# A change to a kernel

A Trainium2 kernel in raw Bass for eight cores. Each change is traced through the code before it is run; then its result is given, and at the end why.

## The inputs

From the reference program:

~~~python
D_MODEL = 1024
BATCH = 4
SEQ = 8192
DEPTH = 1
ATTN_HEADS = 8
HEAD_DIM = 64
ATTN_QK_WIDTH = ATTN_HEADS * 2 * HEAD_DIM
ATTN_V_WIDTH = ATTN_HEADS * 2 * HEAD_DIM
ATTN_WIDTH = ATTN_V_WIDTH
CONV_WIDTH = D_MODEL
CONV_K = 3
N_BRANCHES = 2
NUM_BUCKETS = 32
MAX_DISTANCE = 128
Q_BLOCK = 128
DEEPNORM_ALPHA = (2.0 * DEPTH) ** 0.25
DEEPNORM_BETA = (8.0 * DEPTH) ** -0.25
LN_EPS = 1e-5
RMS_EPS = 1e-5
NEG_INF = -1e30
IN_WIDTHS = [ATTN_QK_WIDTH, ATTN_QK_WIDTH, ATTN_V_WIDTH, ATTN_WIDTH,
             CONV_WIDTH, CONV_WIDTH, CONV_WIDTH, CONV_WIDTH]
IN_SPLITS = [int(s) for s in np.cumsum(IN_WIDTHS)[:-1]]
IN_TOTAL = int(sum(IN_WIDTHS))
kernel_name = "hybrid_diffattn_shortconv_gated_merge"
def setup_inputs(seed: int = 0) -> dict:
    key = jax.random.key(seed)
    ks = jax.random.split(key, 24)
    f32 = jnp.float32
    d = D_MODEL
    x = jax.random.normal(ks[0], (BATCH, SEQ, d), f32)
    c = jax.random.normal(ks[1], (BATCH, d), f32)
    w_ada = jax.random.normal(ks[2], (DEPTH, d, 3 * d), f32) * (d ** -0.5) * 0.1
    b_ada = jax.random.normal(ks[3], (DEPTH, 3 * d), f32) * 0.02
    col_scale = [1.0, 1.0, DEEPNORM_BETA, 1.0, 1.0, 1.0, DEEPNORM_BETA, 1.0]
    pieces = [jax.random.normal(kk, (DEPTH, d, wdt), f32) * (d ** -0.5) * sc
              for kk, wdt, sc in zip(jax.random.split(ks[4], len(IN_WIDTHS)), IN_WIDTHS, col_scale)]
    w_in = jnp.concatenate(pieces, axis=-1)
    lambda_q1 = jax.random.normal(ks[5], (DEPTH, HEAD_DIM), f32) * 0.1
    lambda_k1 = jax.random.normal(ks[6], (DEPTH, HEAD_DIM), f32) * 0.1
    lambda_q2 = jax.random.normal(ks[7], (DEPTH, HEAD_DIM), f32) * 0.1
    lambda_k2 = jax.random.normal(ks[8], (DEPTH, HEAD_DIM), f32) * 0.1
    subln_gain = 1.0 + 0.02 * jax.random.normal(ks[9], (DEPTH, 2 * HEAD_DIM), f32)
    rel_bias = jax.random.normal(ks[10], (NUM_BUCKETS, ATTN_HEADS), f32) * 0.3
    conv_w = jax.random.normal(ks[11], (DEPTH, CONV_K, CONV_WIDTH), f32) * (CONV_K ** -0.5)
    w_branch = jax.random.normal(ks[12], (DEPTH, N_BRANCHES, ATTN_WIDTH, d), f32) * (ATTN_WIDTH ** -0.5) * DEEPNORM_BETA
    w_gate = jax.random.normal(ks[13], (DEPTH, d, N_BRANCHES * d), f32) * (d ** -0.5)
    b_gate = jax.random.normal(ks[14], (DEPTH, N_BRANCHES * d), f32) * 0.1
    w_out = jax.random.normal(ks[15], (DEPTH, d, d), f32) * (d ** -0.5) * DEEPNORM_BETA
    ln_gain = 1.0 + 0.02 * jax.random.normal(ks[16], (DEPTH, d), f32)
    ln_bias = 0.02 * jax.random.normal(ks[17], (DEPTH, d), f32)
    return {"x": x, "c": c, "w_ada": w_ada, "b_ada": b_ada, "w_in": w_in,
            "lambda_q1": lambda_q1, "lambda_k1": lambda_k1, "lambda_q2": lambda_q2, "lambda_k2": lambda_k2,
            "subln_gain": subln_gain, "rel_bias": rel_bias, "conv_w": conv_w, "w_branch": w_branch,
            "w_gate": w_gate, "b_gate": b_gate, "w_out": w_out, "ln_gain": ln_gain, "ln_bias": ln_bias}
~~~

## The kernel

This version passes the check below. Parts that the changes do not touch are left out, as marked.

~~~python
import math
from contextlib import ExitStack
import numpy as np
import concourse.bass as bass
import concourse.mybir as mybir
from concourse.bass_utils import run_bass_kernel_spmd
F32 = mybir.dt.float32
BF16 = mybir.dt.bfloat16
ALU = mybir.AluOpType
AF = mybir.ActivationFunctionType
AX = mybir.AxisListType
D = 1024
S = 8192
NCORES = 8
LN_EPS = 1e-5
RMS_EPS = 1e-5
LAMBDA_INIT = 0.8 - 0.6 * math.exp(0.0)
ALPHA = 2.0 ** 0.25
NF = 512
class _Op:
    __slots__ = ("eng", "fn", "dma", "deps", "need", "sem", "val", "prev", "idx")
class Sched:
    NP = 12
    def __init__(self, nc, es):
        self.nc = nc
        self.es = es
        self.sem = {}
        self.cnt = {}
# ... lines 29 to 33 left out
        self.waited = {}
        self.ops = []
        self.n = 0
        self.fam = {}
        self.alias = {}
        self.touched = set()
    @staticmethod
    def family(k):
        return (k if isinstance(k, str) else k[0]).rstrip("0123456789")
    def add(self, eng, fn, reads=(), writes=(), dma=False):
        op = _Op()
        op.eng, op.fn, op.dma = eng, fn, dma
        op.need, op.sem, op.val, op.prev = False, None, None, 0
        op.idx = self.n
        self.n += 1
        cand = []
        wset = set(writes)
        for k in reads:
            if k in wset:
                continue
            w = self.lastw.get(k)
            if w is not None:
                cand.append(w)
        for k in wset:
            w = self.lastw.get(k)
            if w is not None:
                cand.append(w)
            cand.extend(self.readers.get(k, ()))
        for k in list(reads) + list(wset):
            if k in self.touched:
                continue
            self.touched.add(k)
            f = self.family(k)
            self.fam.setdefault(f, []).append(k)
            for g in self.alias.get(f, ()):
                for k2 in self.fam.get(g, ()):
                    w = self.lastw.get(k2)
                    if w is not None:
                        cand.append(w)
                    cand.extend(self.readers.get(k2, ()))
        latest = {}
        deps = []
        seen = set()
        for d in cand:
            if id(d) in seen:
                continue
            seen.add(id(d))
            if d.dma:
                deps.append(d)
                continue
            if d.eng == "pe" and eng == "pe" and not dma:
                continue
            cur = latest.get(d.eng)
            if cur is None or d.idx > cur.idx:
                latest[d.eng] = d
        for d in latest.values():
            d.need = True
            deps.append(d)
        op.deps = deps
        for k in wset:
            self.lastw[k] = op
            self.readers[k] = []
        for k in reads:
            if k not in wset:
                self.readers.setdefault(k, []).append(op)
        self.ops.append(op)
        return op
    def dma(self, eng, out, in_, reads=(), writes=()):
        return self.add(eng, lambda e: e.dma_start(out=out, in_=in_), reads, writes, dma=True)
    def _pool(self, q):
        if q not in self.dpool:
            self.dpool[q] = [self.es.enter_context(self.nc.semaphore(f"d_{q}_{i}")) for i in range(self.NP)]
            self.dval[q] = [0] * self.NP
            self.dcnt[q] = 0
        return self.dpool[q]
    def run(self):
        nc = self.nc
        ops, self.ops = self.ops, []
        for op in ops:
            if op.dma:
                pool = self._pool(op.eng)
                i = self.dcnt[op.eng]
                self.dcnt[op.eng] += 1
                slot = i % self.NP
                op.sem = pool[slot]
                op.prev = self.dval[op.eng][slot]
                self.dval[op.eng][slot] += 16
                op.val = self.dval[op.eng][slot]
            elif op.need:
                if op.eng not in self.sem:
                    self.sem[op.eng] = self.es.enter_context(nc.semaphore(f"s_{op.eng}"))
                    self.cnt[op.eng] = 0
                self.cnt[op.eng] += 1
                op.sem = self.sem[op.eng]
# ... lines 128 to 132 left out
        def mk(e):
            def body(eng):
                waited = sched.waited.setdefault(e, {})
                for op in by.get(e, ()):
                    w = {}
# ... lines 138 to 147 left out
                    for k, (sem, val) in w.items():
                        if waited.get(k, 0) < val:
                            eng.wait_ge(sem, val)
                            waited[k] = val
                    ins = op.fn(eng)
# ... lines 153 to 156 left out
                if e in sched.dpool:
                    for slot, sem in enumerate(sched.dpool[e]):
                        v = sched.dval[e][slot]
                        k = id(sem)
                        if v > 0 and waited.get(k, 0) < v:
                            eng.wait_ge(sem, v)
                            waited[k] = v
            return body
# ... lines 165 to 170 left out
class Mem:
    def __init__(self, nc, sc):
        self.nc, self.sc = nc, sc
        self.cur = 0
        self.dead = []
    class Scope:
        def __init__(self, mem):
            self.mem = mem
        def __enter__(self):
            self.es = ExitStack()
            self.base = self.mem.cur
            self.live = []
            return self
        def __exit__(self, *a):
            self.mem.dead += self.live
            self.mem.cur = self.base
            self.es.close()
        def __call__(self, name, shape, dt=F32):
# ... lines 189 to 200 left out
            return self.es.enter_context(m.nc.sbuf_tensor(name, list(shape), dt))
    def scope(self):
        return Mem.Scope(self)
def MM(out, lhsT, rhs, start=True, stop=True):
    return lambda e: e.matmul(out, lhsT, rhs, start=start, stop=stop)
def TR(out, in_, idn):
    return lambda e: e.transpose(out, in_, idn)
def ACTV(out, in_, func, bias=None, scale=None):
    kw = {}
    if bias is not None:
        kw["bias"] = bias
    if scale is not None:
        kw["scale"] = scale
    return lambda e: e.activation(out, in_, func, **kw)
def TT(out, in0, in1, op):
    return lambda e: e.tensor_tensor(out, in0, in1, op)
def TS(out, in0, s1, s2, op0, op1=None):
    if op1 is None:
        return lambda e: e.tensor_scalar(out, in0, s1, None, op0)
    return lambda e: e.tensor_scalar(out, in0, s1, s2, op0, op1)
def STT(out, in0, scalar, in1, op0, op1):
    return lambda e: e.scalar_tensor_tensor(out, in0, scalar, in1, op0, op1)
def CP(out, in_):
    return lambda e: e.tensor_copy(out, in_)
def MSET(out, v):
    return lambda e: e.memset(out, v)
def build_nc():
    nc = bass.Bass("TRN2", target_bir_lowering=False)
    def din(name, shape, dt=F32):
        return nc.dram_tensor(name, list(shape), dt, kind="ExternalInput").ap()
# ... lines 231 to 253 left out
    out = nc.dram_tensor("out", [4096, D], F32, kind="ExternalOutput").ap()
    skind = "Internal"
    kT_scr = nc.dram_tensor("kT_scr", [8, 128, S], BF16, kind=skind).ap()
    v_scr = nc.dram_tensor("v_scr", [8, 128, 64, 130], BF16, kind=skind).ap()
    qT_scr = nc.dram_tensor("qT_scr", [8, 128, 4096], BF16, kind=skind).ap()
    uT_scr = nc.dram_tensor("uT_scr", [8, 128, 8, 512], BF16, kind=skind).ap()
    o_scr = nc.dram_tensor("o_scr", [4096, D], BF16, kind=skind).ap()
    ya_scr = nc.dram_tensor("ya_scr", [8, 128, 8, 512], BF16, kind=skind).ap()
    yc_scr = nc.dram_tensor("yc_scr", [8, 128, 8, 512], BF16, kind=skind).ap()
    fp_scr_t = nc.dram_tensor("fp_scr", [8, NF], F32, kind=skind)
    fp_scr = fp_scr_t.ap()
    with ExitStack() as es:
        sc = Sched(nc, es)
        mem = Mem(nc, sc)
        PS = [es.enter_context(nc.psum_tensor(f"ps{i}", [128, 1024], F32)) for i in range(4)]
        PSB = [p.bitcast(BF16) for p in PS]
        def bk(i, h=None):
            if h is None:
                return [("ps", i, 0), ("ps", i, 1)]
            return [("ps", i, h)]
        def pv(b, n=512):
            return PS[b[0]][:, b[1] * 512: b[1] * 512 + n]
        psrot = [4]
        def next_bank():
            i = psrot[0] % 8
            psrot[0] += 1
            return (i // 2, i % 2)
        ev = [0]
        def evac(out_ap, in_ap, reads, writes, scale=None, bias=None):
            ev[0] += 1
            if ev[0] % 2 == 0:
                if scale is None:
                    sc.add("dve", CP(out_ap, in_ap), reads=reads, writes=writes)
                elif bias is None:
                    sc.add("dve", TS(out_ap, in_ap, scale, None, ALU.mult), reads=reads, writes=writes)
                else:
                    sc.add("dve", TS(out_ap, in_ap, scale, bias, ALU.mult, ALU.add), reads=reads, writes=writes)
            else:
                if scale is None:
                    sc.add("act", ACTV(out_ap, in_ap, AF.Copy), reads=reads, writes=writes)
                elif bias is None:
                    sc.add("act", ACTV(out_ap, in_ap, AF.Copy, scale=scale), reads=reads, writes=writes)
                else:
                    sc.add("act", ACTV(out_ap, in_ap, AF.Identity, bias=bias, scale=scale), reads=reads, writes=writes)
        def bn(out_ap, in_ap, reads, writes):
            sc.add("dve", lambda e: e.bn_stats(out_ap, in_ap), reads=reads, writes=writes)
        def bna(out_ap, in_ap, reads, writes):
            sc.add("dve", lambda e: e.bn_aggr(out_ap, in_ap), reads=reads, writes=writes)
        def wsrc(w, c0, n=256):
            return w[:, c0:c0 + n].rearrange("(k p) c -> p k c", p=128)
        sp_ = es.enter_context(mem.scope())
# ... lines 305 to 311 left out
        gain08 = sp_("gain08", [128, 128])
        uTh = sp_("uTh", [128, 8, 128], BF16)
        hmask = sp_("hmask", [128, 128])
        TPb = sp_("TPb", [128, 8, 4, 64], BF16)
# ... lines 316 to 318 left out
        QORD = [0, 11, 1, 10, 2, 9, 3, 15, 4, 14, 5, 13, 6, 12, 7, 8]
        UORD = [x_ for y_ in range(8) for x_ in (15 - y_, y_)]
        with mem.scope() as sba:
# ... lines 322 to 337 left out
            with mem.scope() as sb0:
# ... lines 339 to 351 left out
                def ld_x(t):
                    s = t % 2
                    sc.dma("sp", xt[s][:], x_kv[t * 512:(t + 1) * 512, :].rearrange("(a p) d -> p a d", p=128),
                           writes=[("xt", s)])
# ... lines 356 to 359 left out
                def ld_ada(k):
                    sc.dma("sp", ringf[k % 4], w_ada[k * 128:(k + 1) * 128, 0:2048], writes=ringk[k % 4])
# ... lines 362 to 365 left out
                def pump_wa(n):
                    for _ in range(n):
                        if wq_a:
                            dst_, key_, base_, c0_ = wq_a.pop(0)
                            s_ = ctr[0] % 2
                            ctr[0] += 1
                            sc.dma("sp", stg[s_][:], wsrc(w_in, base_ + c0_), writes=[("stgA", s_)])
                            if s_ == 0:
                                sc.add("act", ACTV(dst_[:, :, c0_:c0_ + 256], stg[s_][:], AF.Copy), reads=[("stgA", s_)],
                                       writes=[(key_, c0_ // 256)])
                            else:
                                sc.add("dve", CP(dst_[:, :, c0_:c0_ + 256], stg[s_][:]), reads=[("stgA", s_)],
                                       writes=[(key_, c0_ // 256)])
# ... lines 379 to 406 left out
                sc.add("act", ACTV(fps[:], PS[2][0:8, 0:NF], AF.Exp, bias=nrb[:, 0:1]), reads=["nrb"],
                       writes=bk(2, 0) + ["fps"])
                sc.dma("act", fp_scr, fps[:], reads=["fps"], writes=["fp_scr"])
                for hf in range(2):
                    for dl in range(2):
                        sc.dma("act", TPf[64 * hf:64 * hf + 64, :, dl, :],
                               bass.AP(fp_scr_t, hf * 256 + 128 * (1 - dl), [[1, 64], [NF, 8], [1, 64]]),
                               reads=["fp_scr"], writes=[("TPf", hf, dl)])
                def ln_stats(s):
                    for a in range(4):
                        for hh in range(2):
                            bn(stats[s][:, a, hh * 6:(hh + 1) * 6], xt[s][:, a, hh * 512:(hh + 1) * 512],
                               [("xt", s)], [("stats", s, a, hh)])
                        bna(mv[s][:, a, :], stats[s][:, a, :], [("stats", s, a, 0), ("stats", s, a, 1)], [("mv", s, a)])
                    sc.add("dve", TS(rstd[s][:], mv[s][:, :, 1], LN_EPS, None, ALU.add),
                           reads=[("mv", s, a) for a in range(4)], writes=[("rstd", s)])
                    sc.add("pool", TT(rstd[s][:], rstd[s][:], mhalf[:, 0:4], ALU.pow), reads=["mhalf"],
                           writes=[("rstd", s)])
                    for a in range(4):
                        sc.add("dve", TS(xn[s][:, a, :], xt[s][:, a, :], mv[s][:, a, 0:1], rstd[s][:, a:a + 1],
                                         ALU.subtract, ALU.mult),
                               reads=[("xt", s), ("mv", s, a), ("rstd", s)], writes=[("xn", s, a)])
                ln_stats(0)
                for k in range(8):
                    for cb in range(4):
                        sc.add("pe", MM(PS[cb // 2][:, (cb % 2) * 512:(cb % 2 + 1) * 512], crep[:, k, :],
                                        ringf[k % 4][:, cb * 512:(cb + 1) * 512], start=(k == 0), stop=(k == 7)),
                               reads=ringk[k % 4] + ["crep"], writes=bk(cb // 2, cb % 2))
                    if k < 4:
                        ld_ada(k + 4)
                    if k in (0, 1):
                        pump_wa(1)
                for i in range(2):
                    sc.add("dve", TT(prod[:], PS[i][:].rearrange("p (b x) -> p b x", b=8),
                                     bass.AP(ident_f, 0, [[128, 128], [0, 8], [1, 128]]), ALU.mult),
                           reads=["ident_f"], writes=bk(i) + ["prod"])
                    sc.add("dve", (lambda o_, i_: lambda e: e.reduce_sum(o_, i_, AX.X))(modc[:, 8 * i:8 * i + 8], prod[:]),
                           reads=["prod"], writes=[("modc", i)])
                    sc.add("dve", TT(modc[:, 8 * i:8 * i + 8], modc[:, 8 * i:8 * i + 8], bac[:, 8 * i:8 * i + 8], ALU.add),
                           reads=["bac"], writes=[("modc", i)])
                sc.add("dve", TS(scale1[:], modc[:, 8:16], 1.0, None, ALU.add), reads=[("modc", 1)], writes=["scale1"])
                mk_ = [("modc", 0), "scale1"]
                pump_wa(2)
                ld_x(1)
                sc.add("dve", MSET(TPb[:, :, 0, :], 0.0), writes=["TPb0"])
                sc.add("dve", MSET(TPb[:, :, 3, :], 1.0), writes=["TPb3"])
            qsb = sba("qsb", [128, 8, 512], BF16)
            vsb = [sba(f"vsb{i}", [128, 4, 8, 130], BF16) for i in range(2)]
            def ln_uT(s):
                for dmc in range(8):
                    b = next_bank()
                    for a in range(4):
                        sc.add("pe", TR(PSB[b[0]][:, b[1] * 1024 + a * 128: b[1] * 1024 + (a + 1) * 128],
                                        xn[s][:, a, dmc * 128:(dmc + 1) * 128], ident[:]),
                               reads=[("xn", s, a), "ident"], writes=bk(*b))
                    evac(uT[s][:, dmc, :], PSB[b[0]][:, b[1] * 1024: b[1] * 1024 + 512],
                         reads=mk_, writes=bk(*b) + [("uT", s, dmc)],
                         scale=scale1[:, dmc:dmc + 1], bias=modc[:, dmc:dmc + 1])
            KT, VT, QT = [None, None], [None, None], [None, None]
            def load_piece(h, pc):
                hs = h % 2
                sc.dma("sp", QT[hs][:, pc * 1024:(pc + 1) * 1024], qT_scr[h][:, pc * 1024:(pc + 1) * 1024],
                       reads=[("qT_scr", 2 * pc), ("qT_scr", 2 * pc + 1)], writes=[("QT", hs, pc)])
                sc.dma("sp", KT[hs][:, pc * 2048:(pc + 1) * 2048], kT_scr[h][:, pc * 2048:(pc + 1) * 2048],
                       reads=[("kT_scr", t) for t in range(4 * pc, 4 * pc + 4)], writes=[("KT", hs, pc)])
                sc.dma("sp", VT[hs][:, pc * 16:(pc + 1) * 16, :], v_scr[h][:, pc * 16:(pc + 1) * 16, :],
                       reads=[("v_scr", t, a) for t in range(4 * pc, 4 * pc + 4) for a in range(4)],
                       writes=[("VT", hs, pc)])
# ... lines 475 to 551 left out
            with mem.scope() as sbh:
# ... lines 553 to 556 left out
                for hh in range(2):
                    bn(sth[:, hh * 6:(hh + 1) * 6], xh[:, hh * 512:(hh + 1) * 512], ["xh"], [("sth", hh)])
                bna(mvh[:], sth[:], [("sth", 0), ("sth", 1)], ["mvh"])
                sc.add("dve", TS(rsh[:], mvh[:, 1:2], LN_EPS, None, ALU.add), reads=["mvh"], writes=["rsh"])
                sc.add("pool", TT(rsh[:], rsh[:], mhalf[:, 0:1], ALU.pow), reads=["mhalf"], writes=["rsh"])
                a_tile(12)
                sc.add("dve", TS(xhn[:], xh[:], mvh[:, 0:1], rsh[:, 0:1], ALU.subtract, ALU.mult),
                       reads=["xh", "mvh", "rsh"], writes=["xhn"])
                a_tile(13)
                for dmc in range(8):
                    b = next_bank()
                    sc.add("pe", TR(PSB[b[0]][:, b[1] * 1024: b[1] * 1024 + 128], xhn[:, dmc * 128:(dmc + 1) * 128],
                                    ident[:]),
                           reads=["xhn", "ident"], writes=bk(*b))
                    evac(uTh[:, dmc, :], PSB[b[0]][:, b[1] * 1024: b[1] * 1024 + 128], reads=mk_,
                         writes=bk(*b) + [("uTh", dmc)], scale=scale1[:, dmc:dmc + 1], bias=modc[:, dmc:dmc + 1])
                a_tile(14)
            a_last = a_tile
        s1 = es.enter_context(mem.scope())
        wX = s1("wX", [128, 32768], BF16)
        wXv = wX[:].rearrange("p (k c) -> p k c", k=8)
        uTc = [s1(f"uTc{i}", [128, 8, 512], BF16) for i in range(2)]
        stgW = s1("stgW", [128, 8, 256])
        with mem.scope() as sbb:
            KT[0] = sbb("KT0", [128, S], BF16)
            VT[0] = sbb("VT0", [128, 64, 130], BF16)
            QT[0] = sbb("QT0", [128, 4096], BF16)
            NPB = 7
            PB = [sbb(f"PB{i}", [128, 2, 2, 256], BF16) for i in range(NPB)]
            for fam_, old_ in (("KT", ("xt",)), ("VT", ("xt", "stgA")), ("QT", ("stgA",))):
                assert sc.alias[fam_] == set(old_), (fam_, sc.alias[fam_])
            for pc in range(3):
                load_piece(0, pc)
            a_last(15)
            load_piece(0, 3)
            QT[1] = sbb("QT1", [128, 4096], BF16)
            KT[1] = sbb("KT1", [128, S], BF16)
            VT[1] = sbb("VT1", [128, 64, 130], BF16)
            NE = 4
            RL = [sbb(f"RL{i}", [128, 2, 2]) for i in range(NE)]
            NR = [sbb(f"NR{i}", [128, 2]) for i in range(NE)]
            T2 = [sbb(f"TX{i}", [128, 2, 128]) for i in range(NE)]
            XO = [sbb(f"XO{i}", [128, 2, 128]) for i in range(NE)]
            BS = [sbb(f"BS{i}", [128, 2, 6]) for i in range(NE)]
            MV = [sbb(f"MV{i}", [128, 2, 2]) for i in range(NE)]
            MQ = [sbb(f"MQ{i}", [128, 2]) for i in range(NE)]
            ON = [sbb(f"ON{i}", [128, 2, 128], BF16) for i in range(NE)]
            LAG = 2
            units = []
            post = {}
            strip = 0
            for h in range(8):
                for jj in (QORD if h == 0 else UORD):
                    for u in range(2 * jj + 2):
                        units.append((h, jj, u, strip))
                    last = len(units) - 1
                    for n_, nm in ((2, "x"), (3, "b"), (4, "o")):
                        post.setdefault(last + LAG + n_ - 1, []).append((nm, h, jj, strip))
                    strip += 1
            NU = len(units)
            def stage1(n):
                h, jj, u, st = units[n]
                s = n % 2
                hs = h % 2
                c0 = 128 if u == 2 * jj + 1 else 0
                qs = slice(jj * 256 + c0, (jj + 1) * 256)
                for a in range(2):
                    kb = 2 * u + a
                    for m in range(2):
                        rows = slice(64 * m, 64 * m + 64)
                        sc.add("pe", MM(PS[s][:, m * 512 + a * 256 + c0:m * 512 + a * 256 + 256],
                                        KT[hs][rows, kb * 128:(kb + 1) * 128], QT[hs][rows, qs]),
                               reads=[("KT", hs, kb // 16), ("QT", hs, jj // 4)], writes=bk(s, m))
            def stage2(n):
                h, jj, u, st = units[n]
                s = n % 2
                if jj == 14 and u == 4 and h + 1 < 8:
                    for pc in range(4):
                        load_piece(h + 1, pc)
                p = n % NPB
                pk = [("PB", p)]
                c0 = 128 if u == 2 * jj + 1 else 0
                src = PS[s][:].rearrange("p (m a x) -> p m a x", m=2, a=2)
                dst = PB[p][:].rearrange("p a m x -> p m a x")
                sc.add("act", ACTV(dst[:, :, :, c0:256], src[:, :, :, c0:256], AF.Exp), reads=[], writes=bk(s) + pk)
                tk = ["TPb", "TPb0", "TPb3"]
                if u == 2 * jj - 1:
                    tab = bass.AP(TPb, h * 256 + 128, [[2048, 128], [0, 2], [1, 64]])
                    o_ = PB[p][:, 1, :, 0:64]
                    sc.add("dve", TT(o_, o_, tab, ALU.mult), reads=tk, writes=pk)
                elif u >= 2 * jj:
                    w = 192 if u == 2 * jj else 128
                    tab = bass.AP(TPb, h * 256 + 64, [[2048, 128], [-64, 2], [0, 2], [1, w]])
                    o_ = PB[p][:, :, :, c0:c0 + w]
                    sc.add("dve", TT(o_, o_, tab, ALU.mult), reads=tk, writes=pk)
            def pvmm(n):
                h, jj, u, st = units[n]
                hs, p, e = h % 2, n % NPB, 2 + st % 2
                for c in range(2):
                    if c == 0 and u == 2 * jj + 1:
                        continue
                    for m in range(2):
                        for a in range(2):
                            kb = 2 * u + a
                            sc.add("pe", MM(PS[e][:, c * 512 + m * 129:c * 512 + m * 129 + 129],
                                            PB[p][:, a, m, c * 128:(c + 1) * 128], VT[hs][:, kb, 0:129],
                                            start=(kb == 0 and m == 0), stop=(m == 1 and kb == 4 * jj + 1 + 2 * c)),
                                   reads=[("PB", p), ("VT", hs, kb // 16)], writes=bk(e, c))
            def finish(nm, h, jj, st):
                e = st % NE
                pe_ = 2 + st % 2
                acc = [[PS[pe_][:, c * 512 + m * 129:c * 512 + m * 129 + 129] for m in range(2)] for c in range(2)]
                if nm == "x":
                    dens = bass.AP(PS[pe_], 128, [[1024, 128], [512, 2], [129, 2]])
                    sc.add("dve", (lambda o_, i_: lambda en: en.reciprocal(o_, i_))(RL[e][:], dens),
                           reads=[], writes=bk(pe_) + [("RL", e)])
                    sc.add("dve", TS(NR[e][:], RL[e][:, :, 1], neglam[:, 0:1], None, ALU.mult),
                           reads=[("RL", e), "neglam"], writes=[("NR", e)])
                    for c in range(2):
                        sc.add("dve", TS(T2[e][:, c, :], acc[c][1][:, 0:128], NR[e][:, c:c + 1], None, ALU.mult),
                               reads=[("NR", e)], writes=bk(pe_, c) + [("TX", e, c)])
                        sc.add("dve", STT(XO[e][:, c, :], acc[c][0][:, 0:128], RL[e][:, c, 0:1], T2[e][:, c, :],
                                          ALU.mult, ALU.add),
                               reads=[("RL", e), ("TX", e, c)], writes=bk(pe_, c) + [("XO", e, c)])
                elif nm == "b":
                    for c in range(2):
                        bn(BS[e][:, c, :], XO[e][:, c, :], [("XO", e, c)], [("BS", e, c)])
                        bna(MV[e][:, c, :], BS[e][:, c, :], [("BS", e, c)], [("MV", e, c)])
                    sc.add("dve", STT(MQ[e][:], MV[e][:, :, 0], 1.0, MV[e][:, :, 0], ALU.mult, ALU.mult),
                           reads=[("MV", e, 0), ("MV", e, 1)], writes=[("MQ", e)])
                    sc.add("dve", STT(MQ[e][:], MQ[e][:], RMS_EPS, MV[e][:, :, 1], ALU.add, ALU.add),
                           reads=[("MV", e, 0), ("MV", e, 1)], writes=[("MQ", e)])
                    sc.add("pool", TT(MQ[e][:], MQ[e][:], mhalf[:, 0:2], ALU.pow), reads=["mhalf"], writes=[("MQ", e)])
                elif nm == "o":
                    for c in range(2):
                        sc.add("dve", STT(ON[e][:, c, :], XO[e][:, c, :], MQ[e][:, c:c + 1], gain08[:], ALU.mult, ALU.mult),
                               reads=[("XO", e, c), ("MQ", e), "gain08"], writes=[("ON", e, c)])
                    sc.dma("sp", o_scr[jj * 256:(jj + 1) * 256, h * 128:(h + 1) * 128].rearrange("(c p) d -> p c d", c=2),
                           ON[e][:], reads=[("ON", e, 0), ("ON", e, 1)], writes=[("o_scr", jj // 2, h, jj % 2)])
            xq = list(range(16))
            def x_cast(i):
                sc.add("dve", CP(wXv[:, :, i * 256:(i + 1) * 256], stgW[:]), reads=["stgW"], writes=[("wX", i)])
            def x_load(i):
                sc.dma("sp", stgW[:], wsrc(w_in, 4096 + i * 256), writes=["stgW"])
            def ld_u(j):
                sc.dma("sp", uTc[j % 2][:], uT_scr[j], reads=[("uT_scr", j)], writes=[("uTc", j % 2)])
            stage1(0)
            stage1(1)
            for n in range(NU + LAG + 12):
                if n < NU:
                    stage2(n)
                if 0 <= n - LAG < NU:
                    pvmm(n - LAG)
                if n + 2 < NU:
                    stage1(n + 2)
                for f_ in post.get(n, []):
                    finish(*f_)
                if n >= 200 and (n - 200) % 100 == 0 and (n - 200) // 100 <= 16:
                    i = (n - 200) // 100
                    if i > 0:
                        x_cast(i - 1)
                    if i < 16:
                        x_load(i)
                if n in (1900, 1950):
                    ld_u((n - 1900) // 50)
        s2 = es.enter_context(mem.scope())
        wza = s2("wza", [128, 8, 1024], BF16)
        W1 = s2("Wa", [128, 8, 4, 512], BF16)
        oT = s2("oT", [128, 4, D], BF16)
        psrot[0] = 0
        def mm8(b, w3, wkey, rhs_list, rkeys, n=512):
            for k in range(8):
                sc.add("pe", MM(pv(b, n), w3(k), rhs_list[k], start=(k == 0), stop=(k == 7)),
                       reads=rkeys + [wkey], writes=bk(*b))
        def wxc(c0):
            return (lambda k: wXv[:, k, c0:c0 + 128]), ("wX", c0 // 256)
        y_blocks = [(wza[:, :, i * 256:(i + 1) * 256], ("wza", i), w_in, 3072 + i * 256) for i in range(4)]
        srcs = [(w_gate, 0), (w_gate, 1024), (w_branch[0], 0), (w_branch[1], 0)]
        for i in range(2):
            for ty in range(4):
                y_blocks.append((W1[:, :, ty, i * 256:(i + 1) * 256], ("Wa", ty, i), srcs[ty][0], srcs[ty][1] + i * 256))
        def ld_o(j):
            sc.dma("sp", oT[:], o_scr[j * 512:(j + 1) * 512, :].rearrange("(a p) c -> p a c", p=128),
                   reads=[("o_scr", j, h, o) for h in range(8) for o in range(2)], writes=["oT"])
# ... lines 741 to 750 left out
            def halo(cb):
                b1 = next_bank()
                mm8(b1, *wxc(1024 + cb * 128), hl, hk, n=128)
                b2 = next_bank()
                mm8(b2, *wxc(2048 + cb * 128), hl, hk, n=128)
                sc.add("dve", TT(vh[:, cb, :], pv(b1, 128), hmask[:], ALU.mult), reads=["hmask"],
                       writes=bk(*b1) + [("vh", cb)])
                sc.add("dve", TT(vh[:, cb, :], pv(b2, 128), vh[:, cb, :], ALU.mult), reads=[],
                       writes=bk(*b2) + [("vh", cb)])
# ... lines 760 to 838 left out
            def z_load():
                if nld[0] < len(z_blocks):
                    q = nld[0]
                    nld[0] += 1
                    sc.dma("sp", stgs[q % 3], wsrc(z_blocks[q][2], z_blocks[q][3]), writes=[stgk[q % 3]])
# ... lines 844 to 856 left out
            def ld_c(j):
                sc.dma("sp", yc[:], yc_scr[j], reads=[("yc_scr", j)], writes=["ycy"])
# ... lines 859 to 944 left out
def _bucket(n):
    if n < 16:
        return n
    v = np.log(np.float32(n) / np.float32(16.0)) / np.float32(math.log(128 / 16)) * np.float32(16.0)
    return min(16 + int(np.float32(v)), 31)
# ... lines 950 to 988 left out
    for core in range(NCORES):
# ... lines 990 to 1011 left out
def out_rows(core):
    return np.arange(S).reshape(64, 2, 64)[:, core % 2].reshape(-1)
_NC_CACHE = {}
def kernel(**inputs):
    if "nc" not in _NC_CACHE:
        _NC_CACHE["nc"] = build_nc()
    nc = _NC_CACHE["nc"]
    maps = make_in_maps(inputs)
    res = run_bass_kernel_spmd(nc, maps, core_ids=list(range(NCORES)))
    outp = np.empty((4, S, D), np.float32)
    for core in range(NCORES):
        b, half = core // 2, core % 2
        o = np.asarray(res.results[core]["out"]).reshape(64, 64, D)
        outp[b].reshape(64, 2, 64, D)[:, half] = o
    return outp
~~~

## The check

Each version is built for the chip and then run in the instruction-level simulator with its race detector on. The run must end, and the outputs must be finite and agree with the reference within bounds. A version can fail by a data race, a semaphore race, a deadlock, NaN or inf, wrong values, a read of memory that it has not written, or a refusal by the build. The simulator fills memory that was never written with NaN and refuses most reads of bytes that still belong to an earlier tile.

## Change 1, to the kernel above

~~~diff
--- before.py
+++ after.py
@@ -265,8 +265,10 @@
     with ExitStack() as es:
         sc = Sched(nc, es)
         mem = Mem(nc, sc)
-        PS = [es.enter_context(nc.psum_tensor(f"ps{i}", [128, 1024], F32)) for i in range(4)]
-        PSB = [p.bitcast(BF16) for p in PS]
+        PSA = es.enter_context(nc.psum_tensor("ps", [128, 4096], F32))
+        PSAB = PSA.bitcast(BF16)
+        PS = [PSA[:, i * 1024:(i + 1) * 1024] for i in range(4)]
+        PSB = [PSAB[:, i * 2048:(i + 1) * 2048] for i in range(4)]
         def bk(i, h=None):
             if h is None:
                 return [("ps", i, 0), ("ps", i, 1)]
@@ -437,7 +439,7 @@
                     if k in (0, 1):
                         pump_wa(1)
                 for i in range(2):
-                    sc.add("dve", TT(prod[:], PS[i][:].rearrange("p (b x) -> p b x", b=8),
+                    sc.add("dve", TT(prod[:], PS[i].rearrange("p (b x) -> p b x", b=8),
                                      bass.AP(ident_f, 0, [[128, 128], [0, 8], [1, 128]]), ALU.mult),
                            reads=["ident_f"], writes=bk(i) + ["prod"])
                     sc.add("dve", (lambda o_, i_: lambda e: e.reduce_sum(o_, i_, AX.X))(modc[:, 8 * i:8 * i + 8], prod[:]),
@@ -581,8 +583,8 @@
             KT[0] = sbb("KT0", [128, S], BF16)
             VT[0] = sbb("VT0", [128, 64, 130], BF16)
             QT[0] = sbb("QT0", [128, 4096], BF16)
-            NPB = 7
-            PB = [sbb(f"PB{i}", [128, 2, 2, 256], BF16) for i in range(NPB)]
+            NPB = 5
+            PB = [sbb(f"PB{i}", [128, 4, 448], BF16) for i in range(NPB)]
             for fam_, old_ in (("KT", ("xt",)), ("VT", ("xt", "stgA")), ("QT", ("stgA",))):
                 assert sc.alias[fam_] == set(old_), (fam_, sc.alias[fam_])
             for pc in range(3):
@@ -592,95 +594,127 @@
             QT[1] = sbb("QT1", [128, 4096], BF16)
             KT[1] = sbb("KT1", [128, S], BF16)
             VT[1] = sbb("VT1", [128, 64, 130], BF16)
-            NE = 4
+            NE = 3
             RL = [sbb(f"RL{i}", [128, 2, 2]) for i in range(NE)]
             NR = [sbb(f"NR{i}", [128, 2]) for i in range(NE)]
-            T2 = [sbb(f"TX{i}", [128, 2, 128]) for i in range(NE)]
-            XO = [sbb(f"XO{i}", [128, 2, 128]) for i in range(NE)]
+            AC = [sbb(f"AC{i}", [128, 2, 258]) for i in range(NE)]
             BS = [sbb(f"BS{i}", [128, 2, 6]) for i in range(NE)]
             MV = [sbb(f"MV{i}", [128, 2, 2]) for i in range(NE)]
             MQ = [sbb(f"MQ{i}", [128, 2]) for i in range(NE)]
             ON = [sbb(f"ON{i}", [128, 2, 128], BF16) for i in range(NE)]
             LAG = 2
+            for i in range(NPB):
+                sc.add("pool", MSET(PB[i][:, :, 0:64], 0.0), writes=[("PB", i)])
+            POS3 = {(0, 0): 0, (1, 0): 256, (0, 1): 512, (1, 1): 768, (2, 0): 1024, (2, 1): 1280}
+            ORD3 = [(0, 0), (0, 1), (1, 0), (2, 1), (2, 0), (1, 1)]
+            POSD = {(3, 0): 0, (0, 0): 64, (1, 0): 320, (2, 0): 512, (1, 1): 640, (2, 1): 832, (3, 1): 960, (0, 1): 1024}
+            ORDD = [(2, 0), (0, 1), (0, 0), (1, 1), (1, 0), (2, 1), (3, 0), (3, 1)]
             units = []
             post = {}
             strip = 0
             for h in range(8):
                 for jj in (QORD if h == 0 else UORD):
-                    for u in range(2 * jj + 2):
-                        units.append((h, jj, u, strip))
+                    nb = 4 * jj
+                    sizes = [3] * (nb // 3) if nb % 3 == 0 else (
+                        [3] * (nb // 3) + [2] if nb % 3 == 2 else [3] * (nb // 3 - 1) + [2, 2])
+                    k0 = 0
+                    for u, sz_ in enumerate(sizes):
+                        units.append((h, jj, u, strip, k0, sz_))
+                        k0 += sz_
+                    units.append((h, jj, len(sizes), strip, k0, 4))
                     last = len(units) - 1
-                    for n_, nm in ((2, "x"), (3, "b"), (4, "o")):
-                        post.setdefault(last + LAG + n_ - 1, []).append((nm, h, jj, strip))
+                    for n_, nm in ((0, "a"), (1, "x"), (2, "b"), (3, "o")):
+                        post.setdefault(last + LAG + n_, []).append((nm, h, jj, strip))
                     strip += 1
             NU = len(units)
+            def piece(jj, k0, nb, i, m):
+                x0 = 64 * i if nb == 4 else 0
+                return (POSD if nb == 4 else POS3)[i, m], x0, 256 - x0
+            RUN = {2: 256, 3: 384, 4: 320}
+            def col(nb, pos):
+                return 448 * (pos // RUN[nb]) + 64 + pos % RUN[nb]
             def stage1(n):
-                h, jj, u, st = units[n]
+                h, jj, u, st, k0, nb = units[n]
                 s = n % 2
                 hs = h % 2
-                c0 = 128 if u == 2 * jj + 1 else 0
-                qs = slice(jj * 256 + c0, (jj + 1) * 256)
-                for a in range(2):
-                    kb = 2 * u + a
-                    for m in range(2):
-                        rows = slice(64 * m, 64 * m + 64)
-                        sc.add("pe", MM(PS[s][:, m * 512 + a * 256 + c0:m * 512 + a * 256 + 256],
-                                        KT[hs][rows, kb * 128:(kb + 1) * 128], QT[hs][rows, qs]),
-                               reads=[("KT", hs, kb // 16), ("QT", hs, jj // 4)], writes=bk(s, m))
+                for i, m in (ORDD if nb == 4 else [o_ for o_ in ORD3 if o_[0] < nb]):
+                    kb = k0 + i
+                    pos, x0, w = piece(jj, k0, nb, i, m)
+                    rows = slice(64 * m, 64 * m + 64)
+                    bnk = 3 * s + pos // 512
+                    sc.add("pe", MM(PSA[:, 1536 * s + pos:1536 * s + pos + w],
+                                    KT[hs][rows, kb * 128:(kb + 1) * 128],
+                                    QT[hs][rows, jj * 256 + x0:(jj + 1) * 256]),
+                           reads=[("KT", hs, kb // 16), ("QT", hs, jj // 4)], writes=bk(bnk // 2, bnk % 2))
             def stage2(n):
-                h, jj, u, st = units[n]
+                h, jj, u, st, k0, nb = units[n]
                 s = n % 2
-                if jj == 14 and u == 4 and h + 1 < 8:
+                if jj == 14 and u == 3 and h + 1 < 8:
                     for pc in range(4):
                         load_piece(h + 1, pc)
                 p = n % NPB
                 pk = [("PB", p)]
-                c0 = 128 if u == 2 * jj + 1 else 0
-                src = PS[s][:].rearrange("p (m a x) -> p m a x", m=2, a=2)
-                dst = PB[p][:].rearrange("p a m x -> p m a x")
-                sc.add("act", ACTV(dst[:, :, :, c0:256], src[:, :, :, c0:256], AF.Exp), reads=[], writes=bk(s) + pk)
+                w = {2: 1024, 3: 1536, 4: 1280}[nb]
+                bw = [k_ for b_ in range(3 * s, 3 * s + (w + 511) // 512) for k_ in bk(b_ // 2, b_ % 2)]
+                sc.add("act", ACTV(PB[p][:, :, 64:64 + w // 4],
+                                    PSA[:, 1536 * s:1536 * s + w].rearrange("p (g x) -> p g x", g=4), AF.Exp), reads=[], writes=bw + pk)
                 tk = ["TPb", "TPb0", "TPb3"]
-                if u == 2 * jj - 1:
+                if nb < 4 and k0 + nb == 4 * jj:
+                    c0_, c1_ = (col(nb, POS3[nb - 1, m]) for m in range(2))
                     tab = bass.AP(TPb, h * 256 + 128, [[2048, 128], [0, 2], [1, 64]])
-                    o_ = PB[p][:, 1, :, 0:64]
+                    o_ = bass.AP(PB[p], c0_, [[1792, 128], [c1_ - c0_, 2], [1, 64]])
                     sc.add("dve", TT(o_, o_, tab, ALU.mult), reads=tk, writes=pk)
-                elif u >= 2 * jj:
-                    w = 192 if u == 2 * jj else 128
-                    tab = bass.AP(TPb, h * 256 + 64, [[2048, 128], [-64, 2], [0, 2], [1, w]])
-                    o_ = PB[p][:, :, :, c0:c0 + w]
+                elif nb == 4:
+                    tab = bass.AP(TPb, h * 256 + 64, [[2048, 128], [0, 2], [1, 128]])
+                    o_ = bass.AP(PB[p], 128, [[1792, 128], [1344, 2], [1, 128]])
+                    sc.add("dve", TT(o_, o_, tab, ALU.mult), reads=tk, writes=pk)
+                    tab = bass.AP(TPb, h * 256 + 64, [[2048, 128], [0, 2], [0, 2], [1, 128]])
+                    o_ = bass.AP(PB[p], 512, [[1792, 128], [448, 2], [192, 2], [1, 128]])
+                    sc.add("dve", TT(o_, o_, tab, ALU.mult), reads=tk, writes=pk)
+                    tab = bass.AP(TPb, h * 256 + 64, [[2048, 128], [0, 2], [1, 64]])
+                    o_ = bass.AP(PB[p], 64, [[1792, 128], [1344, 2], [1, 64]])
                     sc.add("dve", TT(o_, o_, tab, ALU.mult), reads=tk, writes=pk)
             def pvmm(n):
-                h, jj, u, st = units[n]
-                hs, p, e = h % 2, n % NPB, 2 + st % 2
+                h, jj, u, st, k0, nb = units[n]
+                hs, p = h % 2, n % NPB
                 for c in range(2):
-                    if c == 0 and u == 2 * jj + 1:
-                        continue
-                    for m in range(2):
-                        for a in range(2):
-                            kb = 2 * u + a
-                            sc.add("pe", MM(PS[e][:, c * 512 + m * 129:c * 512 + m * 129 + 129],
-                                            PB[p][:, a, m, c * 128:(c + 1) * 128], VT[hs][:, kb, 0:129],
+                    for i in range(nb):
+                        if nb == 4 and c == 0 and i > 1:
+                            continue
+                        kb = k0 + i
+                        for m in range(2):
+                            pos, x0, w = piece(jj, k0, nb, i, m)
+                            if nb == 4:
+                                q0 = col(nb, pos) + c * 128 - x0
+                            else:
+                                q0 = col(nb, pos + c * 128)
+                            lhs = bass.AP(PB[p], q0, [[1792, 128], [1, 128]])
+                            sc.add("pe", MM(PS[3][:, c * 512 + m * 129:c * 512 + m * 129 + 129], lhs, VT[hs][:, kb, 0:129],
                                             start=(kb == 0 and m == 0), stop=(m == 1 and kb == 4 * jj + 1 + 2 * c)),
-                                   reads=[("PB", p), ("VT", hs, kb // 16)], writes=bk(e, c))
+                                   reads=[("PB", p), ("VT", hs, kb // 16)], writes=bk(3, c))
             def finish(nm, h, jj, st):
                 e = st % NE
-                pe_ = 2 + st % 2
-                acc = [[PS[pe_][:, c * 512 + m * 129:c * 512 + m * 129 + 129] for m in range(2)] for c in range(2)]
-                if nm == "x":
-                    dens = bass.AP(PS[pe_], 128, [[1024, 128], [512, 2], [129, 2]])
+                if nm == "a":
+                    for c in range(2):
+                        sc.add("dve", CP(AC[e][:, c, :], PS[3][:, c * 512:c * 512 + 258]), reads=[],
+                               writes=bk(3, c) + [("AC", e, c)])
+                elif nm == "x":
+                    dens = bass.AP(AC[e], 128, [[516, 128], [258, 2], [129, 2]])
                     sc.add("dve", (lambda o_, i_: lambda en: en.reciprocal(o_, i_))(RL[e][:], dens),
-                           reads=[], writes=bk(pe_) + [("RL", e)])
+                           reads=[("AC", e, 0), ("AC", e, 1)], writes=[("RL", e)])
                     sc.add("dve", TS(NR[e][:], RL[e][:, :, 1], neglam[:, 0:1], None, ALU.mult),
                            reads=[("RL", e), "neglam"], writes=[("NR", e)])
                     for c in range(2):
-                        sc.add("dve", TS(T2[e][:, c, :], acc[c][1][:, 0:128], NR[e][:, c:c + 1], None, ALU.mult),
-                               reads=[("NR", e)], writes=bk(pe_, c) + [("TX", e, c)])
-                        sc.add("dve", STT(XO[e][:, c, :], acc[c][0][:, 0:128], RL[e][:, c, 0:1], T2[e][:, c, :],
+                        sc.add("dve", TS(AC[e][:, c, 129:257], AC[e][:, c, 129:257], NR[e][:, c:c + 1], None, ALU.mult),
+                               reads=[("NR", e)], writes=[("AC", e, c)])
+                    for c in range(2):
+                        sc.add("dve", STT(AC[e][:, c, 0:128], AC[e][:, c, 0:128], RL[e][:, c, 0:1], AC[e][:, c, 129:257],
                                           ALU.mult, ALU.add),
-                               reads=[("RL", e), ("TX", e, c)], writes=bk(pe_, c) + [("XO", e, c)])
+                               reads=[("RL", e)], writes=[("AC", e, c)])
                 elif nm == "b":
                     for c in range(2):
-                        bn(BS[e][:, c, :], XO[e][:, c, :], [("XO", e, c)], [("BS", e, c)])
+                        bn(BS[e][:, c, :], AC[e][:, c, 0:128], [("AC", e, c)], [("BS", e, c)])
+                    for c in range(2):
                         bna(MV[e][:, c, :], BS[e][:, c, :], [("BS", e, c)], [("MV", e, c)])
                     sc.add("dve", STT(MQ[e][:], MV[e][:, :, 0], 1.0, MV[e][:, :, 0], ALU.mult, ALU.mult),
                            reads=[("MV", e, 0), ("MV", e, 1)], writes=[("MQ", e)])
@@ -689,8 +723,8 @@
                     sc.add("pool", TT(MQ[e][:], MQ[e][:], mhalf[:, 0:2], ALU.pow), reads=["mhalf"], writes=[("MQ", e)])
                 elif nm == "o":
                     for c in range(2):
-                        sc.add("dve", STT(ON[e][:, c, :], XO[e][:, c, :], MQ[e][:, c:c + 1], gain08[:], ALU.mult, ALU.mult),
-                               reads=[("XO", e, c), ("MQ", e), "gain08"], writes=[("ON", e, c)])
+                        sc.add("dve", STT(ON[e][:, c, :], AC[e][:, c, 0:128], MQ[e][:, c:c + 1], gain08[:], ALU.mult, ALU.mult),
+                               reads=[("AC", e, c), ("MQ", e), "gain08"], writes=[("ON", e, c)])
                     sc.dma("sp", o_scr[jj * 256:(jj + 1) * 256, h * 128:(h + 1) * 128].rearrange("(c p) d -> p c d", c=2),
                            ON[e][:], reads=[("ON", e, 0), ("ON", e, 1)], writes=[("o_scr", jj // 2, h, jj % 2)])
             xq = list(range(16))
@@ -711,14 +745,14 @@
                     stage1(n + 2)
                 for f_ in post.get(n, []):
                     finish(*f_)
-                if n >= 200 and (n - 200) % 100 == 0 and (n - 200) // 100 <= 16:
-                    i = (n - 200) // 100
+                if n >= 140 and (n - 140) % 66 == 0 and (n - 140) // 66 <= 16:
+                    i = (n - 140) // 66
                     if i > 0:
                         x_cast(i - 1)
                     if i < 16:
                         x_load(i)
-                if n in (1900, 1950):
-                    ld_u((n - 1900) // 50)
+                if n in (1270, 1303):
+                    ld_u((n - 1270) // 33)
         s2 = es.enter_context(mem.scope())
         wza = s2("wza", [128, 8, 1024], BF16)
         W1 = s2("Wa", [128, 8, 4, 512], BF16)
~~~

### Trace

1. Hunks in order.
- PSUM: four tensors become one `PSA` [128,4096] fp32; `PS`, `PSB` are slices of it. Bank keys stay `("ps", i, h)`, bank 2i+h.
- `PS[i][:]` becomes `PS[i]` in the modc product.
- `NPB` 7→5; `PB` becomes [128,4,448] bf16, row 1792 elements.
- `NE` 4→3; `T2`, `XO` give way to `AC` [128,2,258] fp32. Pool memset of `PB[i][:, :, 0:64]`. New tables `POS3`, `ORD3`, `POSD`, `ORDD`; units of 2 or 3 key blocks and a diagonal unit of 4; post steps a, x, b, o.
- `stage1`: scores in banks 3s..3s+2. `stage2`: one Exp, new mask patterns. `pvmm`: accumulator in banks 6, 7. `finish`: copy to `AC`.
- "o" reads `AC`. `x_cast`, `x_load`, `ld_u` get new trip numbers.

2. Space. PSUM: 4096×4 = 16 KiB, all eight banks, as before. `PB`: 7×2048 = 14336 → 5×3584 = 17920 bytes. `T2`+`XO` 8192 → `AC` 3×2064 = 6192; `ON` drops 512. Growth is about 1 KiB. The total and the alias table are formed in `__call__`, partly left out.

3. Unit counts. `sizes` for nb=4jj: jj=1 gives [2,2]; jj=2 gives [3,3,2]; jj=3 gives [3]×4; jj=0 gives none. Units per strip with the diagonal, jj=0..15: 1,3,4,5,7,8,9,11,12,13,15,16,17,19,20,21, sum 181. NU = 1448. The last `x_cast(15)` is at 140+16×66 = 1196; `ld_u` at 1270 and 1303; all are reached. `jj == 14 and u == 3` exists (20 units) and is the third strip under UORD (15,0,14), after the previous head's last `pvmm`; the `KT`/`VT`/`QT` keys order the reload.

4. Do matmul outputs stay in one bank? POSD ranges: (3,0) 0–64, (0,0) 64–320, (1,0) 320–512, (2,0) 512–640, (1,1) 640–832, (2,1) 832–960, (3,1) 960–1024, (0,1) 1024–1280. They tile 0–1280 without gap or crossing. POS3 pieces are 256 wide at multiples of 256; nb=2 fills 0–1024, nb=3 fills 0–1536. The Exp reads `w` = 1024, 1536, 1280: exactly what was written. `bw` names banks 3s.. for 2, 3, 3 banks, so the bank keys match `bnk`.

5. Exp layout and `col`. nb=4: four groups of 320 at columns 64–384. col(64)=128, col(0)=64, col(320)=512, col(512)=704, col(640)=960, col(832)=1152, col(960)=1408, col(1024)=1472. The masks: offset 128 step 1344 hits 128 and 1472, pieces (0,0), (0,1). Offset 512 with steps 448, 192 hits 512, 704, 960, 1152. Offset 64 step 1344 hits 64 and 1408 with width 64. Table offset 64 is slots 1, 2, the old pattern without the zero and one slots. For the last off-diagonal block, nb=3: col(1024)=1216, col(1280)=1536, widths 64, inside groups 2 and 3; nb=2: col(256)=512, col(768)=1408. All agree.

6. `pvmm` stationary operand. nb=3: pos multiples of 128 and RUN 384, so 128 columns never span a group. nb=4, i=1, c=0: q0 = 512−64 = 448 and 960−64 = 896, the zero pads of groups 1, 2 followed by 64 data columns. i=3, c=1: q0 = 64+128−192 = 0 and 1344, pads of groups 0, 3. Nothing but the memset writes columns 0:64 of a group, under key `("PB", i)`, before the first Exp. `start` at kb=0, m=0 per bank; `stop` at 4jj+1 (c=0) and 4jj+3 (c=1). Finish "a" is added at n = last+LAG, after `pvmm(last)` and before the next strip's first `pvmm`, with `bk(3, c)` on both. That single accumulator is ordered.

7. `AC` reuse, NE=3. Strip st's "o" comes at last+5; strip st+3's "a" at its last+2, at least three units plus later, since only jj=0 has one unit. `dens` offset 128, row 516, steps 258 and 129, names the four denominators, two for each `c`. In-place ops write `("AC", e, c)`, so each waits on the previous one. All on SBUF partitions from 0; legal for DVE.

8. Row tiles in `stage1`. `rows = slice(64 * m, 64 * m + 64)` makes m=0 and m=1 different row tiles. The old code sent them to different banks (`m * 512`, `bk(s, m)`). Does the new layout put both in one bank? POS3: bank 0 holds (0,0), (1,0), both m=0; bank 1 holds (0,1), (1,1), both m=1; bank 2 holds (2,0) at 1024 and (2,1) at 1280, m=0 and m=1. ORD3 issues `(2, 1), (2, 0)` next to each other. POSD: bank 1 holds (2,0) with m=0 and (1,1), (2,1), (3,1) with m=1.

9. Is there a wait between them? `Sched.add` has `if d.eng == "pe" and eng == "pe" and not dma: continue`, so no matmul waits on a matmul. Inside one `stage1` the matmuls wait on the Exp of unit n−2 and on loads; these waits sit in front of a matmul and do not wait for the previous matmul to complete. The Trainium skill, "TensorE: Matmul & The Clock Gate", says matmuls start and end in program order, but those in different row groups run concurrently, about 4 ns apart. The Trainium skill, "PSUM — Partial Sum Buffer", says different row tiles must not access one bank at the same time, that software must synchronise them, and that such writes into one bank and quadrant raise a collision or give wrong sums. Both outputs cover all 128 partitions.

10. First occurrence. Head 0, QORD[0] = 0, unit 0 is a diagonal, `stage1(0)`, s=0. ORDD: (2,0) writes bank 1 from rows 0–63; (0,1) bank 2; (0,0) bank 0; (1,1) writes bank 1 from rows 64–127. Two matmuls lie between, each row tile in turn, which may separate them in time, but no semaphore does. Unit 1 is jj=11 (nb=44, sizes [3]×14+[2]), s=1: (2,1) writes `PSA` columns 2816–3072 and (2,0) directly afterwards 2560–2816, both bank 5, from different row tiles, back to back, with no wait of any kind. This recurs in every 3-block unit.

11. Remaining places. With one PSUM tensor, earlier and later phases still address banks by `pv` and `PSB[b[0]][:, b[1]*1024...]`; slice offsets 2048i bf16 equal 1024i fp32, and keys are unchanged. Uses in `a_tile` and other left-out lines are not printed. The Exp of slot s and `stage1` of slot 1−s use disjoint banks 0–2 and 3–5; `pvmm` uses full 128-row operands in banks 6, 7.

12. Weighing. Indices, masks, zero pads, counts and accumulator order all close. The fault that stands is in steps 8–10: two row tiles write one PSUM bank with nothing but queue order between them, first in bank 1 of unit 0 and adjacently in bank 5 of unit 1, on every schedule. The addresses are disjoint, so values may come out right if the bank rule goes unchecked; a space or alias refusal rests on unprinted lines. The forecast is a PSUM bank conflict, reported as a data race.

Verdict before the run: it fails with a data race (chance of passing: 35 in 100).

### Result

The version failed with a data race.

~~~text
PsumBankConflict: PSUM bank conflict (core 0): PE WRITE(ps) and the earlier PE WRITE(ps) both use PSUM bank 1, partitions 0-31, and nothing orders them: the earlier instruction is PE instruction #3116 and engine PE is only synchronized with PE instructions through #3091. PSUM collision: two Tensor Engine matmuls from different row tiles (stationary operands at SBUF partitions 0 and 64, tiling mode 64x128) write the same PSUM bank quadrant (partitions 0-127 and 0-127) without ordering. The PE array runs different row tiles of one tiling mode concurrently; on trn2 this is NRT error 1004 (PSUM_COLLISION) at 4 or more fp32 columns per matmul and silently wrong sums at 1-2 columns.
Prior Instruction I-3643 :  PE Matmult out=[dt.float32@ps_set+512:[[4096, 128], [1, 128]]] in=[dt.bfloat16@QT0_set+128:[[4096, 64], [1, 128]], dt.bfloat16@KT0_set+256:[[8192, 64], [1, 128]]] start_tensor_calc=True stop_tensor_calc=True tile_size=(64, 128) tile_position=(0, 0) 
Current Instruction I-3647 :  PE Matmult out=[dt.float32@ps_set+640:[[4096, 128], [1, 192]]] in=[dt.bfloat16@QT0_set+262208:[[4096, 64], [1, 192]], dt.bfloat16@KT0_set+524416:[[8192, 64], [1, 128]]] start_tensor_calc=True stop_tensor_calc=True tile_size=(64, 128) tile_position=(64, 0) 
~~~

## Trying a fix

Step 10 found it: I-3643 is piece (2,0) (`ps` offset 512, width 128, row tile 0) and I-3647 is (1,1) (offset 640, width 192, row tile 64), both in bank 1. Three banks cannot separate the row tiles, so `stage1` must make PE wait.

~~~diff
--- before.py
+++ after.py
@@ -638,4 +638,5 @@
                 s = n % 2
                 hs = h % 2
+                tail = {}
                 for i, m in (ORDD if nb == 4 else [o_ for o_ in ORD3 if o_[0] < nb]):
                     kb = k0 + i
@@ -643,8 +644,13 @@
                     rows = slice(64 * m, 64 * m + 64)
                     bnk = 3 * s + pos // 512
-                    sc.add("pe", MM(PSA[:, 1536 * s + pos:1536 * s + pos + w],
+                    op = sc.add("pe", MM(PSA[:, 1536 * s + pos:1536 * s + pos + w],
                                     KT[hs][rows, kb * 128:(kb + 1) * 128],
                                     QT[hs][rows, jj * 256 + x0:(jj + 1) * 256]),
                            reads=[("KT", hs, kb // 16), ("QT", hs, jj // 4)], writes=bk(bnk // 2, bnk % 2))
+                    pm, pop = tail.get(bnk, (m, None))
+                    if pm != m:
+                        pop.need = True
+                        op.deps.append(pop)
+                    tail[bnk] = (m, op)
             def stage2(n):
                 h, jj, u, st, k0, nb = units[n]
~~~

Each change of row tile inside a bank now waits for the earlier matmul's completion increment, in diagonal and three-block units alike; reuse by unit n+2 stays behind the Exp. The awaited matmul is already issued, so no deadlock arises, and no space is added. The left-out part of `run` likely emits same-engine waits, as DVE relies on them. A second fault hidden later in the kernel remains the main risk; the traced indices and masks make it small. Chance of passing: 87 in 100.

The patched version passed the check.

The run confirms that the two row tiles are now ordered wherever they share a bank within one `stage1` call, the bank-5 pair of step 10 included; the patched version was not run on a chip. The forecast guessed at left-out lines of `run`, and the pass bears it out. The patch cures the fault and keeps the layout. It gives up any overlap of such a pair and holds later matmuls behind each wait.

## Why change 1 failed

The deciding rule comes from the message and from the Trainium skill, "PSUM — Partial Sum Buffer": software must order the writes of two row tiles of one tiling mode into one bank quadrant. The kernel before the change had the same skip of TensorE dependencies in `Sched.add`, but `m * 512` gave each row tile its own bank.

By the skill, overlapping writes on a chip give error 1004; whether these two overlap, with two matmuls between, is not run.

The trace in hindsight. Steps 8 to 10 decided it, and they hold. For the check, the two intervening matmuls of step 10 do not order the pair. It also settles step 12's doubts: the bank rule is checked, and the build accepted space and aliases. Steps 2 and 11 rested on left-out lines (`__call__`, `a_tile`). The message names the pair in bank 1 alone, not the adjacent pair in bank 5.

To carry over. When a change repacks the PSUM outputs of matmuls whose operands start at different partitions (here 64-row tiles), compute each output's bank and partition quadrants, and check that the writes of different row tiles into one bank quadrant are ordered, as by a semaphore wait. Queue order on the tensor engine does not supply that order between row tiles of one tiling mode.
